# Last layer's mLSTM low-part subtractions (value and weight remainders) moved from the vector engine to GpSimd

A Trainium2 kernel in raw Bass, reviewed for correctness before it was run.

## The reference

~~~python
import math
import jax
import jax.numpy as jnp
from jax import lax
import numpy as np
D_MODEL = 1024
BATCH = 1
SEQ = 256
DEPTH = 2
GRID_W = 64
CTX_LEN = 256
N_MOD = 9
SC_WIDTH = 512
SC_KSIZE = 3
ML_HEADS = 4
ML_DQK = 128
ML_DV = 256
ML_CHUNK = 64
ML_QK_W = ML_HEADS * ML_DQK
ML_V_W = ML_HEADS * ML_DV
DA_HEADS = 4
DA_HALF = 64
DA_DV = 2 * DA_HALF
DA_QK_W = DA_HEADS * 2 * DA_HALF
DA_V_W = DA_HEADS * DA_DV
Q_BLOCK = 128
ROPE_BASE = 10000.0
FFN_HIDDEN = 2816
ALPHA = (2 * DEPTH) ** 0.25
BETA = (8 * DEPTH) ** -0.25
LN_EPS = 1e-5
kernel_name = 'hybrid_conv_mlstm_diffattn_prefix_block'
def mixer_split_sizes():
    return (SC_WIDTH, SC_WIDTH, SC_WIDTH,
            ML_QK_W, ML_QK_W, ML_V_W, ML_V_W, 4 * ML_HEADS,
            DA_QK_W, DA_QK_W, DA_V_W,
            D_MODEL, D_MODEL, D_MODEL)
def split_cols(z):
    idx = np.cumsum(mixer_split_sizes())[:-1].tolist()
    return jnp.split(z, idx, axis=-1)
def layer_norm(x, g, b):
    xf = x.astype(jnp.float32)
    mu = jnp.mean(xf, axis=-1, keepdims=True)
    var = jnp.mean(jnp.square(xf - mu), axis=-1, keepdims=True)
    return ((xf - mu) * lax.rsqrt(var + LN_EPS) * g + b).astype(x.dtype)
def rms_norm(x, g):
    xf = x.astype(jnp.float32)
    return (xf * lax.rsqrt(jnp.mean(jnp.square(xf), axis=-1, keepdims=True) + LN_EPS) * g).astype(x.dtype)
def post_norm(h, delta, g, b):
    return layer_norm(ALPHA * h + delta, g, b)
def modulate(h, shift, scale):
    return h * (1.0 + scale) + shift
def swiglu(u, w_up, w_down):
    a, v = jnp.split(u @ w_up, 2, axis=-1)
    return (jax.nn.silu(a) * v) @ w_down
def centred_depthwise_conv(z, w):
    k, ch = w.shape
    return lax.conv_general_dilated(z, w[:, None, :].astype(z.dtype), window_strides=(1,),
                                    padding=[(k // 2, k // 2)],
                                    dimension_numbers=('NWC', 'WIO', 'NWC'),
                                    feature_group_count=ch)
def axial_rope_tables(row_ids, col_ids, rot_dim):
    n_freq = rot_dim // 4
    inv = ROPE_BASE ** (-jnp.arange(n_freq, dtype=jnp.float32) / n_freq)
    ang = jnp.concatenate([row_ids[:, None] * inv, col_ids[:, None] * inv], axis=-1)
    return jnp.cos(ang), jnp.sin(ang)
def apply_rope(x, cos, sin):
    x1, x2 = jnp.split(x.astype(jnp.float32), 2, axis=-1)
    return jnp.concatenate([x1 * cos - x2 * sin, x1 * sin + x2 * cos], axis=-1).astype(x.dtype)
def to_heads(a, n_heads):
    b, t, _ = a.shape
    return a.reshape(b, t, n_heads, -1).transpose(0, 2, 1, 3)
def from_heads(a):
    b, h, t, d = a.shape
    return a.transpose(0, 2, 1, 3).reshape(b, t, h * d)
def flip_t(a):
    return jnp.flip(a, axis=2)
def mlstm_chunk_scan(q, k, v, log_i, log_f, state):
    b, h, t, _ = q.shape
    dv = v.shape[-1]
    n_chunks = t // ML_CHUNK
    def chunks(a):
        return jnp.moveaxis(a.reshape(b, h, n_chunks, ML_CHUNK, *a.shape[3:]), 2, 0)
    lower = jnp.tril(jnp.ones((ML_CHUNK, ML_CHUNK), dtype=bool))
    def step(carry, xs):
        C, n, m = carry
        qc, kc, vc, ic, fc = xs
        bcum = jnp.cumsum(fc, axis=-1)
        d_log = jnp.where(lower, bcum[..., :, None] - bcum[..., None, :] + ic[..., None, :], -jnp.inf)
        m_inter = bcum + m[..., None]
        m_t = jnp.maximum(m_inter, jnp.max(d_log, axis=-1))
        w_inter = jnp.exp(m_inter - m_t)
        s = jnp.einsum('bhtd,bhsd->bhts', qc, kc).astype(jnp.float32) * jnp.exp(d_log - m_t[..., None])
        num = w_inter[..., None] * jnp.einsum('bhtd,bhde->bhte', qc, C) + jnp.einsum('bhts,bhse->bhte', s, vc)
        den = w_inter * jnp.einsum('bhtd,bhd->bht', qc, n) + jnp.sum(s, axis=-1)
        h_out = num / jnp.maximum(jnp.abs(den), jnp.exp(-m_t))[..., None]
        b_end = bcum[..., -1]
        g_log = b_end[..., None] - bcum + ic
        m_new = jnp.maximum(b_end + m, jnp.max(g_log, axis=-1))
        a_prev = jnp.exp(b_end + m - m_new)
        kw = kc * jnp.exp(g_log - m_new[..., None])[..., None]
        C_new = a_prev[..., None, None] * C + jnp.einsum('bhsd,bhse->bhde', kw, vc)
        n_new = a_prev[..., None] * n + jnp.sum(kw, axis=2)
        return (C_new, n_new, m_new), h_out
    state, hs = lax.scan(step, state, (chunks(q), chunks(k), chunks(v), chunks(log_i), chunks(log_f)))
    return jnp.moveaxis(hs, 0, 2).reshape(b, h, t, dv), state
def mlstm_inputs(mq, mk, mv, mg):
    b, t, _ = mg.shape
    g = mg.astype(jnp.float32).reshape(b, t, 4, ML_HEADS).transpose(2, 0, 3, 1)
    gates = (g[0], g[1], jax.nn.log_sigmoid(g[2]), jax.nn.log_sigmoid(g[3]))
    return (to_heads(mq, ML_HEADS), to_heads(mk, ML_HEADS) * (ML_DQK ** -0.5), to_heads(mv, ML_HEADS), gates)
def bidir_mlstm(q, k, v, gates, state_fwd, state_bwd):
    i_f, i_b, lf_f, lf_b = gates
    h_f, st_f = mlstm_chunk_scan(q, k, v, i_f, lf_f, state_fwd)
    h_b, st_b = mlstm_chunk_scan(flip_t(q), flip_t(k), flip_t(v), flip_t(i_b), flip_t(lf_b), state_bwd)
    return h_f + flip_t(h_b), st_f, st_b
def da_heads(a):
    b, t, _ = a.shape
    return a.reshape(b, t, DA_HEADS, 2, DA_HALF).transpose(0, 2, 3, 1, 4)
def diff_attend(q, k, v, lam):
    s = jnp.einsum('bhjqd,bhjkd->bhjqk', q, k).astype(jnp.float32) * (DA_HALF ** -0.5)
    p = jax.nn.softmax(s, axis=-1)
    w = p[:, :, 0] - lam * p[:, :, 1]
    return jnp.einsum('bhqk,bhkd->bhqd', w.astype(v.dtype), v)
def diff_head_out(o, g, lam_init):
    return from_heads(rms_norm(o, g) * (1.0 - lam_init))
def token_mixer(u, uc, cos, sin, w_in, b_in, conv_w, w_sc, w_ml, w_da, w_o, lam, lam_init, da_g, need_ctx):
    (sb, scg, sx, mq, mk, mv, mo, mg, dq, dk, dv, gs, gm, gd) = split_cols(u @ w_in + b_in)
    (sbc, scc, sxc, mqc, mkc, mvc, moc, mgc, dqc, dkc, dvc, gsc, gmc, gdc) = split_cols(uc @ w_in + b_in)
    y_sc = sb * centred_depthwise_conv(scg * sx, conv_w)
    ql, kl, vl, gl = mlstm_inputs(mq, mk, mv, mg)
    qcm, kcm, vcm, gcm = mlstm_inputs(mqc, mkc, mvc, mgc)
    bsz = ql.shape[0]
    zero = (jnp.zeros((bsz, ML_HEADS, ML_DQK, ML_DV), jnp.float32),
            jnp.zeros((bsz, ML_HEADS, ML_DQK), jnp.float32),
            jnp.zeros((bsz, ML_HEADS), jnp.float32))
    hc_ml, st_f, st_b = bidir_mlstm(qcm, kcm, vcm, gcm, zero, zero)
    hl_ml, _, _ = bidir_mlstm(ql, kl, vl, gl, st_f, st_b)
    y_ml = jax.nn.sigmoid(mo) * from_heads(hl_ml).astype(mo.dtype)
    q_l = apply_rope(da_heads(dq), cos, sin)
    k_l = apply_rope(da_heads(dk), cos, sin)
    v_l = to_heads(dv, DA_HEADS)
    k_c = da_heads(dkc)
    v_c = to_heads(dvc, DA_HEADS)
    k_all = jnp.concatenate([k_l, k_c], axis=3)
    v_all = jnp.concatenate([v_l, v_c], axis=2)
    _, nh, _, t, dh = q_l.shape
    nb = t // Q_BLOCK
    q_blocks = q_l.reshape(bsz, nh, 2, nb, Q_BLOCK, dh).transpose(3, 0, 1, 2, 4, 5)
    o_blocks = lax.map(lambda qb: diff_attend(qb, k_all, v_all, lam), q_blocks)
    o_l = o_blocks.transpose(1, 2, 0, 3, 4).reshape(bsz, nh, t, DA_DV)
    y_da = diff_head_out(o_l, da_g, lam_init)
    y = (jax.nn.sigmoid(gs) * (y_sc @ w_sc) + jax.nn.sigmoid(gm) * (y_ml @ w_ml)
         + jax.nn.sigmoid(gd) * (y_da @ w_da)) @ w_o
    if not need_ctx:
        return y, None
    yc_sc = sbc * centred_depthwise_conv(scc * sxc, conv_w)
    yc_ml = jax.nn.sigmoid(moc) * from_heads(hc_ml).astype(moc.dtype)
    yc_da = diff_head_out(diff_attend(da_heads(dqc), k_c, v_c, lam), da_g, lam_init)
    yc = (jax.nn.sigmoid(gsc) * (yc_sc @ w_sc) + jax.nn.sigmoid(gmc) * (yc_ml @ w_ml)
          + jax.nn.sigmoid(gdc) * (yc_da @ w_da)) @ w_o
    return y, yc
def setup_inputs(seed: int = 0) -> dict:
    key = jax.random.key(seed)
    ks = iter(jax.random.split(key, 32))
    def nrm(shape, s):
        return jax.random.normal(next(ks), shape, jnp.float32) * s
    n_in = sum(mixer_split_sizes())
    f_off = 3 * SC_WIDTH + 2 * ML_QK_W + 2 * ML_V_W + 2 * ML_HEADS
    forget_bias = jnp.tile(jnp.linspace(3.0, 6.0, ML_HEADS, dtype=jnp.float32), 2)
    return {
        'x': nrm((BATCH, SEQ, D_MODEL), 1.0),
        'c': nrm((BATCH, D_MODEL), 1.0),
        'ctx': nrm((BATCH, CTX_LEN, D_MODEL), 1.0),
        'c_ctx': nrm((D_MODEL,), 1.0),
        'w_ada': nrm((DEPTH, D_MODEL, N_MOD * D_MODEL), 0.5 * D_MODEL ** -0.5),
        'b_ada': nrm((DEPTH, N_MOD * D_MODEL), 0.02),
        'ln_g': 1.0 + nrm((DEPTH, 3, D_MODEL), 0.02),
        'ln_b': nrm((DEPTH, 3, D_MODEL), 0.02),
        'ffn1_up': nrm((DEPTH, D_MODEL, 2 * FFN_HIDDEN), D_MODEL ** -0.5),
        'ffn1_down': nrm((DEPTH, FFN_HIDDEN, D_MODEL), BETA * FFN_HIDDEN ** -0.5),
        'ffn2_up': nrm((DEPTH, D_MODEL, 2 * FFN_HIDDEN), D_MODEL ** -0.5),
        'ffn2_down': nrm((DEPTH, FFN_HIDDEN, D_MODEL), BETA * FFN_HIDDEN ** -0.5),
        'w_in': nrm((DEPTH, D_MODEL, n_in), D_MODEL ** -0.5),
        'b_in': nrm((DEPTH, n_in), 0.02).at[:, f_off:f_off + 2 * ML_HEADS].add(forget_bias),
        'conv_w': nrm((DEPTH, SC_KSIZE, SC_WIDTH), SC_KSIZE ** -0.5),
        'w_sc': nrm((DEPTH, SC_WIDTH, D_MODEL), BETA * SC_WIDTH ** -0.5),
        'w_ml': nrm((DEPTH, ML_V_W, D_MODEL), BETA * ML_V_W ** -0.5),
        'w_da': nrm((DEPTH, DA_V_W, D_MODEL), BETA * DA_V_W ** -0.5),
        'w_o': nrm((DEPTH, D_MODEL, D_MODEL), BETA * D_MODEL ** -0.5),
        'lam_q1': nrm((DEPTH, DA_HALF), 0.1),
        'lam_k1': nrm((DEPTH, DA_HALF), 0.1),
        'lam_q2': nrm((DEPTH, DA_HALF), 0.1),
        'lam_k2': nrm((DEPTH, DA_HALF), 0.1),
        'da_norm_g': 1.0 + nrm((DEPTH, DA_DV), 0.02),
    }
def reference(x, c, ctx, c_ctx, w_ada, b_ada, ln_g, ln_b, ffn1_up, ffn1_down, ffn2_up, ffn2_down,
              w_in, b_in, conv_w, w_sc, w_ml, w_da, w_o, lam_q1, lam_k1, lam_q2, lam_k2, da_norm_g):
    n_tok = x.shape[1]
    ROWS = n_tok // GRID_W
    row_ids = jnp.repeat(jnp.arange(ROWS, dtype=jnp.float32), GRID_W)
    col_ids = jnp.tile(jnp.arange(GRID_W, dtype=jnp.float32), ROWS)
    cos, sin = axial_rope_tables(row_ids, col_ids, DA_HALF)
    h, hc = x, ctx
    for l in range(DEPTH):
        last = l == DEPTH - 1
        mods = jnp.split((jax.nn.silu(c) @ w_ada[l] + b_ada[l])[:, None, :], N_MOD, axis=-1)
        mods_c = jnp.split(jax.nn.silu(c_ctx) @ w_ada[l] + b_ada[l], N_MOD, axis=-1)
        h = post_norm(h, 0.5 * mods[2] * swiglu(modulate(h, mods[0], mods[1]), ffn1_up[l], ffn1_down[l]),
                      ln_g[l, 0], ln_b[l, 0])
        hc = post_norm(hc, 0.5 * mods_c[2] * swiglu(modulate(hc, mods_c[0], mods_c[1]), ffn1_up[l], ffn1_down[l]),
                       ln_g[l, 0], ln_b[l, 0])
        lam_init = 0.8 - 0.6 * math.exp(-0.3 * l)
        lam = (jnp.exp(jnp.sum(lam_q1[l].astype(jnp.float32) * lam_k1[l].astype(jnp.float32)))
               - jnp.exp(jnp.sum(lam_q2[l].astype(jnp.float32) * lam_k2[l].astype(jnp.float32))) + lam_init)
        y, yc = token_mixer(modulate(h, mods[3], mods[4]), modulate(hc, mods_c[3], mods_c[4]), cos, sin,
                            w_in[l], b_in[l], conv_w[l], w_sc[l], w_ml[l], w_da[l], w_o[l],
                            lam, lam_init, da_norm_g[l], not last)
        h = post_norm(h, mods[5] * y, ln_g[l, 1], ln_b[l, 1])
        h = post_norm(h, 0.5 * mods[8] * swiglu(modulate(h, mods[6], mods[7]), ffn2_up[l], ffn2_down[l]),
                      ln_g[l, 2], ln_b[l, 2])
        if not last:
            hc = post_norm(hc, mods_c[5] * yc, ln_g[l, 1], ln_b[l, 1])
            hc = post_norm(hc, 0.5 * mods_c[8] * swiglu(modulate(hc, mods_c[6], mods_c[7]), ffn2_up[l], ffn2_down[l]),
                           ln_g[l, 2], ln_b[l, 2])
    return h
_drawn_inputs = setup_inputs
def setup_inputs(seed=0):
    import zlib
    import numpy as np
    out = dict(_drawn_inputs(seed))
    spreads = {}
    factors = {'lam_q1': 3.371, 'lam_k1': 8.0, 'lam_q2': 8.0, 'lam_k2': 8.0, 'da_norm_g': 45.346}
    for name, (base, spread) in spreads.items():
        noise = np.random.default_rng([zlib.crc32(name.encode()), seed]).standard_normal(out[name].shape)
        drawn = base * np.exp(spread * noise) if base else spread * noise
        out[name] = jnp.asarray(drawn.astype(out[name].dtype))
    for name, factor in factors.items():
        out[name] = (out[name] * factor).astype(out[name].dtype)
    return out
~~~

## The kernel before

This version passed the check below.

Parts that the change does not touch are left out, as marked.

~~~python
import math
import numpy as np
import concourse.bass as bass
from concourse import mybir
F32 = mybir.dt.float32
F32R = mybir.dt.float32r
ACT = mybir.ActivationFunctionType
ALU = mybir.AluOpType
AXX = mybir.AxisListType.X
P = 128
D = 1024
KD = D // P
SEG = 256
TOK = 2 * SEG
TT = TOK // P
DEPTH = 2
FH = 2816
KF = FH // P
N_IN = 9232
MG_COL = 4608
GRID_W = 64
HEADS = 4
DQK = 128
DA_HALF = 64
ALPHA = (2 * DEPTH) ** 0.25
EPS = 1e-5
N_MOD = 9
MODT = N_MOD * KD
DOWN_K = [range(0, 6), range(6, 12), range(12, 17), range(17, 22)]
LAST_K = [range(0, 6), range(6, 12), range(12, 18), range(18, 22)]
RAW = 2
RAW_LATE = 4
SPLIT = 4
CH_UP, CH_DOWN, CH_PROJ, CH_WO = 2 * KF, 4 * KD, 52, KD
BLOCK = 4 * P
FOLDS = 8
ADA_BLOCKS = N_MOD * D // BLOCK
SEC = {"sb": 0, "cg": 4, "sx": 8, "mq": 12, "mk": 16, "mv": 20, "mo": 28,
       "dq": 36, "dk": 40, "dv": 44, "gs": 48, "gm": 56, "gd": 64}
ADA_OF = {(0, "up0"): 4, (0, "down0"): 13, (0, "up1"): 16, (1, "up0"): 25, (1, "down0"): 34}
UP_BODIES, DOWN_BODIES = KF // 2, KD // 2
ADA_UP = UP_BODIES - 2
ADA_BEGIN = {(0, "up0"): 1, (0, "up1"): 2, (1, "up0"): 2}
ADA_DOWN = {0: 3, 1: 2}
PEELED = 4
ADA_STEP = {0: 0, 1: 1, 2: 2, 4: 3}
assert ADA_OF[1, "up0"] + ADA_UP == ADA_OF[1, "down0"] == DEPTH * ADA_BLOCKS - ADA_DOWN[1]
NORMS = 3 * DEPTH
LAG = (0, 0, 2, 4)
SLABS = [(b, j) for half in (0, 1) for j in range(4) for b in (half, half + 2)]
STAGE_WHOLE = (1, 8, 9)
SLABS_BESIDE = {1: (10,), 2: (11,), 3: (12,), 4: (13,), 5: (14, 15)}
STAGE_SPLITS = [i for i in range(len(SLABS)) if i not in STAGE_WHOLE]
EARLY_SPLITS = sum(i < 8 for i in STAGE_SPLITS)
STATS_AFTER, SPREAD_AFTER = 2, 4
CENTRED_WO = (3, 4, 0, 1, 2, 5, 6, 7)
POOL_TILES = (4, 5, 6)
DEFERRED = 5
PAIRED = {6: range(0, 3)}
WIDE = SEG + 2
ITEM = [[0], [1], [2, 3], [4, 5], [6, 7]]
ITEM_OF = [0, 1, 2, 2, 3, 3, 4, 4]
CTX, LAT = (0, slice(0, SEG)), (1, slice(SEG, TOK))
FIRST_ITEMS = [(order, item) for items in ((0, 1, 2), (3, 4)) for order in (0, 1) for item in items]
FIRST_TILES = [(order, k) for ks in (range(0, KD // 2), range(KD // 2, KD)) for order in (0, 1) for k in ks]
# ... lines 66 to 110 left out
GATES_BEHIND = (8, 8, 9, 12, 13)
def proj_order(layer):
# ... lines 113 to 117 left out
        order += [("gates", part) for part, behind in enumerate(GATES_BEHIND) if behind == n]
    order += [("sx", 1), ("sb", 1), ("ml_gates", 0), ("cg", 2)]
    fill = [("dq", 0), ("sx", 2), ("sb", 2), ("cg", 3), ("dk", 0),
            ("dq", 1), ("sx", 3), ("sb", 3), ("dk", 1), ("mo", 0),
            ("dq", 2), ("mo", 1), ("mo", 2), ("mo", 3), ("dk", 2),
            ("dq", 3), ("mo", 4), ("mo", 5), ("dk", 3), ("mo", 6)]
    for h in range(HEADS):
        if layer == DEPTH - 1:
            ahead = h + 1 < HEADS
            order += [("ml_v", h)] * (h == 0) + [("ml_s", h, s) for s in range(TT)] + [("ml_p", h)] + fill[0:3]
            order += [("qk_high", h + 1)] * ahead + fill[3:4] + [("ml_n", h, 2), ("ml_n", h, 3)]
            order += [("qk_low", h + 1), ("ml_v", h + 1)] * ahead + fill[4:5]
            order += [("ml_h", h, 2), ("ml_h", h, 3), ("ml_t", h)]
            del fill[0:5]
            continue
        order += [("ml_v", h)] * (h == 0) + [("ml_s", h, s) for s in range(TT)] + [("ml_p", h)] + fill[0:2]
        order += [("ml_n", h, 0), ("ml_n", h, 1)] + fill[2:3] + [("qk_high", h + 1)] * (h + 1 < HEADS)
        order += [("ml_h", h, 0), ("ml_n", h, 2), ("ml_h", h, 1), ("ml_n", h, 3)] + fill[3:4]
        order += [("qk_low", h + 1), ("ml_v", h + 1)] if h + 1 < HEADS else []
        order += [("ml_h", h, 2), ("ml_h", h, 3), ("ml_t", h)] + fill[4:5]
        del fill[0:5]
    order += [("rope", 0), ("rope", 4), ("mo", 7), ("rope", 1), ("rope", 5), ("ysplit", 0), ("ysplit", 1)]
    order += [("dv", 0), ("rope", 2), ("rope", 6), ("ysplit", 2), ("ysplit", 3)]
    order += [("dv", 1), ("rope", 3), ("rope", 7), ("ysplit", 4), ("ysplit", 5)]
    order += [("dv", 2), ("q_high", 0), ("dv", 3), ("k_high", 0), ("q_low", 0), ("k_low", 0), ("ysplit", 6), ("ysplit", 7)]
    return order
def evacuation_order(order, layer, vector):
    order = list(order)
    for h in range(HEADS):
        if layer == DEPTH - 1:
            s3 = order.index(("ml_s", h, 3))
            parts = [("ml_p", h, 0), ("ml_p", h, 1)]
            if vector:
                order[s3:s3 + 4] = [order[s3 + 2], order[s3], order[s3 + 3]] + parts
            else:
                order[s3:s3 + 3] = [order[s3 + 2], parts[0], order[s3], parts[1]]
        elif vector:
            n0 = order.index(("ml_n", h, 0))
            order[n0 - 1:n0 + 2] = order[n0:n0 + 2] + order[n0 - 1:n0]
    return order
ORDERS = [proj_order(layer) for layer in range(DEPTH)]
ROPES = [step[1] for step in ORDERS[0] if step[0] == "rope"]
EVAC_ENGINE = {"mq": "act", "mk": "dve", "mv": "dve", "cg": "act", "sx": "dve", "sb": "dve",
               "mo": "act", "dv": "dve", "dq": "act", "dk": "act"}
VALUES = {"mv": 0, "dv": 3}
VALUE_TILES = (("mv", 0, 2), ("mv", 4, 4), ("mv", 2, 2), ("dv", 0, 4))
GATE_COLS = 16
VALUE_WIDTH = [n * P + (GATE_COLS if group == 0 else 0) for group, (_, _, n) in enumerate(VALUE_TILES)]
X_ONLY = {"cg", "sx", "sb", "mq", "mo", "dq"}
def proj_plan(order):
    plan, r, n, a, d = {}, 0, 0, 0, 0
    for step in order:
        if step[0] in EVAC_ENGINE:
            plan[step] = (r, n, a, d)
            r += 1
            n += 1
            a += EVAC_ENGINE[step[0]] == "act"
            d += EVAC_ENGINE[step[0]] == "dve"
    assert n == CH_PROJ
    return plan, r, a, d
def attention_units(layer):
    tiles = range(2 if layer == DEPTH - 1 else 0, TT)
    return [(head, t, range(2 if t < 2 else 4)) for head in range(HEADS) for t in tiles], 16 * layer
def units_of_head(layer):
    return len(attention_units(layer)[0]) // HEADS
def head_parts(layer, p):
    parts = {}
    for head in range(1, HEADS):
        first = 4 * (head - 1)
        if layer == DEPTH - 1:
            parts[first] = [("q_high", head)]
            parts[first + 1] = [("q_low", head), ("k_high", head)]
            parts[first + 2] = [("k_low", head)]
            continue
        for t in range(TT):
            parts.setdefault(first + t, []).append(("q_high", head, t))
            parts.setdefault(first + t + 1, []).append(("q_low", head, t))
        parts.setdefault(first + 1, []).append(("k_high", head))
        parts.setdefault(first + 2, []).append(("k_low", head))
    return parts.get(p, [])
def gate_order(layer):
    units = len(attention_units(layer)[0])
    every = 2 * KD // units
    order = []
    for p in range(2 * KD):
# ... lines 203 to 217 left out
        if p == 0 and every == 1:
            order.append(("scores", 0))
        if every == 1 or p % 4 > 1:
            order += head_parts(layer, p)
    last = [("outputs", units - 1), ("rms", 0)]
# ... lines 223 to 229 left out
GATE_ORDERS = [gate_order(layer) for layer in range(DEPTH)]
GATE_KN = {"gs": KD, "gm": KD, "gd": KD, "sc": 4, "ml": 8, "da": 4}
GATE_CHUNKS = [[step for step in order if step[0] in GATE_KN] for order in GATE_ORDERS]
# ... lines 233 to 235 left out
PLANS, PROJ_R, PROJ_A, PROJ_D = zip(*(proj_plan(order) for order in ORDERS))
NTH_PROJ = {v[1]: k for k, v in PLANS[0].items()}
FIRST_ML = sum(step[0] in EVAC_ENGINE for step in ORDERS[0][:ORDERS[0].index(("ml_s", 0, 0))])
BESIDE_ML = range(FIRST_ML - 3, FIRST_ML + 5 * HEADS)
assert [NTH_PROJ[n] for n in (FIRST_ML - 5, FIRST_ML - 4)] == [("mv", 10), ("mv", 11)] and FIRST_ML % 4 == 3
FIRST_AFTER = (0, 1, 3, 5)
X_FIRST = ORDERS[0][4:ORDERS[0].index(("mk", 0))]
PROJ_BANK = [n % (2 if n in BESIDE_ML else 4) for n in range(CH_PROJ)]
assert all(n % 4 == v[1] % 4 for n, v in NTH_PROJ.items() if v[0] in VALUES)
assert all(PLANS[layer][step][0] == n for layer in range(DEPTH) for n, step in NTH_PROJ.items())
def value_width(c):
    step = NTH_PROJ.get(c)
    if step is None or step[0] not in VALUES or VALUE_WIDTH[VALUES[step[0]] + step[1] // 4] == BLOCK:
        return None
    return VALUE_WIDTH[VALUES[step[0]] + step[1] // 4]
SCORE_ML = (6, 7, 2, 3)
NUMERATOR = ((6, 7), (2, 3))
# ... lines 253 to 263 left out
BASES, CHUNKS = bases()
def last_chunks(n):
    return BASES[(n - 1) // 3, "down0" if n % 3 == 1 else "down1"][0] + 4 * KD - 4
APART = {last_chunks(n) + q: (n, q) for n in range(1, NORMS) if not is_wo(n) for q in range(4)}
LATE = BASES[DEPTH - 1, "gate"][0]
assert LATE % RAW == 0
FIRST_SLOT = {2: RAW_LATE, 3: RAW_LATE + 1}
def raw_place(base, c, i=0, step=0):
# ... lines 272 to 280 left out
    return (slot, 16 * (before + (r - LATE) // RAW_LATE + 1) + 16 * step // RAW_LATE * i,
            r - RAW_LATE + 1 + step * i)
def segments(s, n, t0):
    if n == 0:
        found = [(max(s * P, t0), TOK)]
# ... lines 286 to 292 left out
KEYS = {("f", 0): [0], ("f", 1): [0, 1], ("f", 2): [0, 1, 2], ("f", 3): [0, 1, 2, 3],
        ("b", 0): [0, 1], ("b", 1): [1], ("b", 2): [0, 1, 2, 3], ("b", 3): [0, 1, 3]}
def build(nc, x, c, ctx, c_ctx, w_ada, b_ada, ln_g, ln_b, ffn1_up, ffn1_down, ffn2_up, ffn2_down,
# ... lines 296 to 298 left out
    def at(name, shape, dtype, offset=None):
        size = int(np.prod(shape[1:])) * 4
        if offset is None:
            offset = spot[0]
            spot[0] += (size + 31) // 32 * 32
# ... lines 304 to 312 left out
    fold_out = nc.dram_tensor("fold_out", (P, 2 * BLOCK), F32)
# ... lines 314 to 347 left out
    KB = 1024
# ... lines 349 to 469 left out
    ps = [nc.alloc_psum_tensor(f"ps{i}", [P, 512], F32) for i in range(8)]
    mean_of, spread_of = (ps[6], ps[4]), (ps[7], ps[5])
    LAST_DOWN = (4, 5)
    OUT_BANKS = ((2, 3), (4, 1))
    def sem(name):
        return nc.alloc_semaphore(name)
# ... lines 476 to 558 left out
    HALF_ROWS = (slice(0, DA_HALF), slice(DA_HALF, P))
# ... lines 560 to 566 left out
    def query_place(layer, head):
        return t0_of(layer) if layer == DEPTH - 1 and head % 2 else 0
    def pw_hi(n, s, b, e):
        if n == 0 and s == 0:
            return ada_round[:, b:e]
# ... lines 572 to 593 left out
    SCORE_BANK, TURN_BANK, OUT_BANK = 4, 6, 7
    TURN_O_BANK = (6, 7, 4, 5)
# ... lines 596 to 612 left out
    SIGMOIDS = ("gs", "gm", "gd")
    def as_rows(a):
        return a.rearrange("(r p) -> r p", p=P)
    VECTOR_ROWS = [(as_rows(c_ctx), 3, 60, 8), (c.rearrange("a (r p) -> (a r) p", p=P), 3, 68, 8)]
# ... lines 617 to 798 left out
    def _(pe):
# ... lines 800 to 820 left out
        def slab(i, es=range(2)):
# ... lines 822 to 839 left out
            elif n is not None:
                m.then_inc(stage_used, 1)
        def turn_sums(half):
            pe.wait_ge(ada_copied, half + 1)
            for t in range(4):
                m = pe.matmul(ps[5 + 2 * half][:, 8 * t:8 * t + 8], ada_row[:, t * P:(t + 1) * P], con[0:16, 1024:1032],
# ... lines 846 to 853 left out
        def ada_columns(block):
            pe.wait_ge(fold_done, block - 3)
            pe.wait_ge(ada_ev, block)
            pe.transpose(ps[4][:, 0:P], fold[:, 0, :], ident).then_inc(ada_turned, 1)
        def chunk(r, slot, bank, parts, cols_of, first=True, last=True, ready=None, signal=chunk_used,
                  after_k=None, then=None):
            pe.wait_ge(lo_done, r + 1)
# ... lines 861 to 1183 left out
        def ml_numerator(layer, head, t):
# ... lines 1185 to 1187 left out
            u = HEADS * layer + head
            pe.wait_ge(pv_split, 9 * u + 5 if t < 2 else 9 * (u + 1))
            if t > first + 1:
                pe.wait_ge(hsum_ready, nth_out(layer, head, t) - 1)
# ... lines 1192 to 1307 left out
    def _(act):
# ... lines 1309 to 1652 left out
        def ml_values(layer, head):
            act.wait_ge(evac_dve, BASES[layer, "proj"][2] + PLANS[layer]["mv", 11][3] + 1)
            if head:
                act.wait_ge(num_ready, nth_out(layer, head - 1, TT - 1) + 1)
            act.activation(vaug_hi[:, :, :], vaug[:, :, head, :], ACT.Copy).then_inc(pv_high, 1)
        def ml_weights(layer, head, half=None):
            act.wait_ge(s_ready, TT * (HEADS * layer + head + 1))
            for s in range(TT) if half is None else (2 * half, 2 * half + 1):
                for n in range(2):
                    act.wait_ge(pw_ready, 8 * (HEADS * layer + head) + 2 * s + n + 1)
                    for b, e in segments(s, n, t0_of(layer))[0]:
                        m = act.activation(pw_hi(n, s, b, e), pw[:, n, s, b:e], ACT.Copy)
                    m.then_inc(pv_high, 1)
        def ml_high(layer, head):
            base, a0, d0 = BASES[layer, "proj"]
# ... lines 1668 to 1740 left out
        def gated_chunk(layer, step):
# ... lines 1742 to 1745 left out
            if z_first:
                act.wait_ge(z_sum, KD * layer + k + 1)
                act.activation(z_hi[:, k, t0:TOK], gate_temp(step)[:, t0:TOK], ACT.Copy).then_inc(z_hi_done, 1)
            ahead(base, n, kn=(GATE_CHUNKS[layer] + [("gs", 0)] * 4)[n + SPLIT][0] in ("sc", "da") and 4 or KD)
            if kind in SIGMOIDS:
                act.wait_ge(chunk_used, base + n + 1)
# ... lines 1752 to 1770 left out
        def mixer(layer):
            t0 = t0_of(layer)
            for step in evacuation_order(ORDERS[layer], layer, vector=False):
                if step[0] == "mq" and layer == DEPTH - 1:
                    continue
# ... lines 1776 to 1781 left out
                elif step[0] == "ml_s":
                    ml_scores(layer, *step[1:])
                elif step[0] in ("ml_v", "ml_p"):
                    (ml_values if step[0] == "ml_v" else ml_weights)(layer, *step[1:])
                elif step[0] == "qk_high":
                    ml_high(layer, step[1])
# ... lines 1788 to 1869 left out
            first_high(q, True)
        for n, a in enumerate((lam_q1, lam_k1, lam_q2, lam_k2)):
            act.dma_start(lam_in[:, :, n, :], a.rearrange("l d -> (l d)").partition_broadcast(P)
                          .rearrange("p (l d) -> p l d", l=DEPTH)).then_inc(lam_landed, 16)
        for order in range(2):
            modulate(0, order, range(KD // 2, KD))
        act.wait_ge(lam_dot, 1)
        act.activation(lam_e[:, :, :], lam_e[:, :, :], ACT.Exp).then_inc(lam_exp, 1)
        silu_table()
        act.wait_ge(zeroed, 2)
        for layer in range(DEPTH):
            for q in range(4):
                act.dma_start(gate_bias[32 * q:32 * q + 4, layer:layer + 1],
                              b_in[layer, MG_COL + 4 * q:MG_COL + 4 * q + 4].rearrange("(p a) -> p a", a=1)
                              ).then_inc(gate_in, 16)
        for layer in range(DEPTH):
            up(layer, 0)
            down(layer, 0)
            mixer(layer)
            up(layer, 1)
            down(layer, 1)
        act.wait_ge(ln_inverse, segs_before(3 * DEPTH) + 1)
        act.wait_ge(mean_taken, 1)
        act.activation(scr[0][:, :], ps[OUT_BANKS[0][0]][:, :], ACT.Identity, scale=stat[:, 0, 6:7], bias=small[:, 1:2]
                       ).then_inc(tail_scaled, 1)
    @block.gpsimd
    def _(pool):
        def late_sums(n):
            for order, (_, seg) in enumerate(seg_order(n)):
                for k in POOL_TILES:
                    own = branch_index(n, k, order)
                    pool.wait_ge(evac_dve, branch_done(n, k, order))
                    if k > POOL_TILES[0]:
                        pool.wait_ge(rest_added, rests_before(n) + len(POOL_TILES) * order + k - POOL_TILES[0])
                    a = h[:, k - 1, seg] if k == pivot_tiles(n) + 1 else scr[5][:, seg]
                    pool.tensor_tensor(scr[5][:, seg], a, h[:, k, seg], ALU.add).then_inc(rest_added, 1)
                    pool.wait_ge(ln_sq, squares_before(n) + own + 1)
                    pool.wait_ge(ln_added, added_before(n) + own - 1)
                    pool.tensor_tensor(scr[2][:, seg], scr[2][:, seg], scr[1][:, seg], ALU.add).then_inc(ln_added, 1)
        def whole_tiles(n):
            s, seg = seg_order(n)[0]
            pool.wait_ge(cols_mod, n + 1)
            for k in ITEM[3] + ITEM[4]:
                pool.wait_ge(ln_xn, xn_count(n, 0, k))
                pool.wait_ge(u_ready, u_count(n, 0, 0) - 2 + ITEM_OF[k])
                m = pool.tensor_scalar(u32_of(n, k), h[:, k, seg], mod_a[:, k, s:s + 1], mod_b[:, k, s:s + 1],
                                       ALU.mult, ALU.add)
                if k == ITEM[ITEM_OF[k]][-1]:
                    m.then_inc(u_whole_done, 1)
        def fold_sums(first, count):
            for block in range(first, first + count):
                pool.wait_ge(fold_landed, 16 * (block - 3))
                for step, n in enumerate((4, 2)):
                    pool.tensor_tensor(fold[:, 0:n, :], fold[:, 0:n, :], fold[:, n:2 * n, :], ALU.add
                                       ).then_inc(fold_half, 1)
                    pool.wait_ge(fold_half, 2 * (block - 4) + step + 1)
                pool.tensor_tensor(fold[:, 0, :], fold[:, 0, :], fold[:, 1, :], ALU.add).then_inc(fold_done, 1)
        def first_u():
            pool.wait_ge(evac_act, 4)
            pool.wait_ge(evac_dve, 4)
            for nth, (order, item) in enumerate(FIRST_ITEMS):
                s, seg = seg_order(0)[order]
                if order == 0 and item in (0, 3):
                    pool.wait_ge(first_mod, 2 if item else 1)
                for k in ITEM[item]:
                    if s or k % 4:
                        m = pool.tensor_scalar(u_first[:, k, seg], h[:, k, seg], mod_a[:, k, s:s + 1],
                                               mod_b[:, k, s:s + 1], ALU.mult, ALU.add)
                if nth:
                    m.then_inc(u_first_done, 1)
        first_u()
        for layer in range(DEPTH):
            fold_sums(ADA_OF[layer, "up0"], ADA_UP)
            fold_sums(ADA_OF[layer, "down0"], ADA_DOWN[layer])
            pool.wait_ge(chunk_used, BASES[layer, "down0"][0] + 4 * KD)
            pool.memset(gate_rows[:, :, :], 0.0).then_inc(rows_cleared, 1)
            pool.wait_ge(ng_steps, 3 * layer + 2)
            pool.tensor_tensor(neg_g[32:64, :], gt[2][0:32, :], neg_g[0:32, :].bitcast(F32), ALU.subtract)
            pool.tensor_tensor(neg_g[96:128, :], gt[6][64:96, :], neg_g[64:96, :].bitcast(F32), ALU.subtract
                               ).then_inc(ng_steps, 1)
            late_sums(3 * layer + 2)
            if layer == 0:
                whole_tiles(2)
                fold_sums(ADA_OF[0, "up1"], ADA_UP)
        pool.wait_ge(up_spread, 2)
        for n in range(CH_UP):
            own = scr[n % 4 // 2 + (2 if n % 2 else 0)][:, SEG:TOK]
            pool.wait_ge(up_moved, n + 1)
            pool.tensor_tensor(own, own, inverse_std, ALU.mult).then_inc(up_scaled, 1)
        pool.wait_ge(rows_landed, 32)
        pool.wait_ge(tail_scaled, 1)
        pool.tensor_tensor(y_out[:, 0, 0:512], shift_row[:, 0:512], scr[0][:, :], ALU.add).then_inc(tail_ready, 1)
    @block.vector
    def _(dve):
        chain = [0]
        def link(ins):
            chain[0] += 1
            ins.then_inc(dve_chain, 1)
            dve.wait_ge(dve_chain, chain[0])
        def mark(ins):
            chain[0] += 1
            ins.then_inc(dve_chain, 1)
            return chain[0]
        def after(value):
            dve.wait_ge(dve_chain, value)
        def split(r, slot, place, kn=KD, width=None):
            dve.wait_ge(hi_done, r + 1)
            wait(dve, chunk_used, split_room(r))
            hi, lo, whole = split_views(r, slot, place[0], kn, width)
            dve.tensor_tensor(lo, whole, hi.bitcast(F32), ALU.subtract).then_inc(lo_done, 1)
        def ahead(base, c, i=0, step=0, kn=KD, width=None):
            r = base + c + SPLIT
# ... lines 1982 to 1993 left out
        def stage_low(n):
            hi, lo = stage_parts(n)
            dve.wait_ge(stage_hi_done, n + 1)
            dve.tensor_tensor(lo, stage[:, STAGE_SPLITS[n], :], hi.bitcast(F32), ALU.subtract).then_inc(stage_lo_done, 1)
        def first_low(q, second):
            hi, lo, whole = split_views(q, q, raw_place(q, 0)[0], KD)
            dve.wait_ge(*((hi_done, q + 1) if second else (first_hi, q + 1)))
            dve.tensor_tensor(first_half(lo, second), first_half(whole, second), first_half(hi, second).bitcast(F32),
                              ALU.subtract).then_inc(lo_done if second else first_lo, 1)
        place_x((1,))
        stage_low(0)
# ... lines 2005 to 2024 left out
        link(dve.tensor_copy(cs_parts[:, :, 12:14], cs[:, :, :]))
        dve.tensor_tensor(cs_parts[:, :, 14:16], cs[:, :, :], cs_parts[:, :, 12:14].bitcast(F32), ALU.subtract
                          ).then_inc(cs_split, 1)
        dve.memset(res_g[:, :], ALPHA)
# ... lines 2029 to 2043 left out
        def lambdas():
            dve.wait_ge(lam_exp, 1)
            for layer in range(DEPTH):
                lam_init = 0.8 - 0.6 * math.exp(-0.3 * layer)
                link(dve.tensor_tensor(neg_lam[:, layer:layer + 1], lam_e[:, layer, 1:2], lam_e[:, layer, 0:1], ALU.subtract))
                link(dve.tensor_scalar(neg_lam[:, layer:layer + 1], neg_lam[:, layer:layer + 1], -lam_init, None, ALU.add))
        def copy_sums(half):
            dve.wait_ge(ada_summed, half + 1)
            dve.tensor_copy(ada_row[:, :], ps[4 + 2 * half][0:16, :]).then_inc(ada_copied, 1)
        def first_columns(half):
            dve.wait_ge(ada_done, half + 1)
            own = slice(half, 4, 2)
            link(dve.tensor_tensor(mods[:, 0:16, :].rearrange("p (b t) s -> p b t s", b=4)[:, own],
                                   ps[5 + 2 * half][:, 0:32].rearrange("p (t b s) -> p b t s", t=4, b=4)[:, own],
                                   cols[:, 0, 0:16].rearrange("p (b t) -> p b t", b=4)[:, own].unsqueeze(3)
                                   .to_broadcast([P, 2, 4, 2]), ALU.add))
            ks = slice(4 * half, 4 * half + 4)
            dve.tensor_copy(mod_b[:, ks, :], mods[:, ks, :])
            link(dve.tensor_scalar(mod_a[:, ks, :], mods[:, KD + 4 * half:KD + 4 * half + 4, :], 1.0, None, ALU.add))
            dve.engine_nop().then_inc(first_mod, 1)
        def first_whole(k):
# ... lines 2065 to 2086 left out
        def low_half(n, order, item):
# ... lines 2088 to 2098 left out
            else:
                whole = u32(n, item)[:, :].rearrange("p (k t) -> p k t", k=2)
            dve.tensor_tensor(u_lo[:, k, seg], whole, u_hi[:, k, seg].bitcast(F32), ALU.subtract).then_inc(u_ready, 1)
        def scaled_low(n, item):
            ks = ITEM[item]
            dve.wait_ge(u_hi_done, u_count(n, 0, ks[0]))
            for k in ks:
                m = dve.scalar_tensor_tensor(u_lo[:, k, 0:SEG], h[:, k, SEG:TOK], mod_a[:, k, 1:2],
                                             u_hi[:, k, 0:SEG].bitcast(F32), ALU.mult, ALU.subtract)
            m.then_inc(u_ready, 1)
        def extra_columns():
            a, b = (v[:, :, SEG:SEG + 2] for v in (u_hi, u_lo))
            dve.tensor_scalar(a[:, :, 0], mod_a[:, :, 1], -1.0, None, ALU.mult)
            link(dve.tensor_copy(a[:, :, 1], mod_b[:, :, 1]))
            dve.scalar_tensor_tensor(b[:, :, 0], mod_a[:, :, 1], -1.0, a[:, :, 0].bitcast(F32), ALU.mult, ALU.subtract)
            dve.tensor_tensor(b[:, :, 1], mod_b[:, :, 1], a[:, :, 1].bitcast(F32), ALU.subtract).then_inc(extra_ready, 1)
        def over(a, n):
            return a.unsqueeze(1).to_broadcast([P, n, SEG])
        def centre(n, ks):
            t = slice(norm_t0(n), TOK)
            dve.wait_ge(ln_pivot_out, n)
            for k in ks:
                dve.tensor_tensor(h[:, k, t], h[:, k, t], scr[3][:, t], ALU.subtract).then_inc(ln_cent, 1)
        def add_squares(n, ks, order=0):
            for k in ks:
# ... lines 2124 to 2148 left out
        def variance(n, order):
# ... lines 2150 to 2152 left out
            link(dve.tensor_tensor(own[:, 4:6], own[:, 0:2], own[:, 0:2], ALU.mult))
            dve.tensor_tensor(own[:, 2:4], own[:, 2:4], own[:, 4:6], ALU.subtract).then_inc(ln_var, 1)
        def inverse(n, order):
            dve.wait_ge(ln_std, segs_before(n) + order + 1)
            dve.reciprocal(stat[:, order, 6:8], stat[:, order, 4:6]).then_inc(ln_inverse, 1)
        def take_mean(n, order, k0, k1):
# ... lines 2159 to 2161 left out
            return mark(dve.tensor_tensor(h[:, k0:k1, seg], h[:, k0:k1, seg], over(mean_of[order][:, seg], k1 - k0),
                                          ALU.subtract))
        def scaled(n, order, item):
            _, seg = seg_order(n)[order]
# ... lines 2166 to 2214 left out
        def up(layer, f):
# ... lines 2216 to 2282 left out
            def deferred_low(p, e):
                dve.wait_ge(g_hi_done, g0 + p + 1)
                dve.tensor_tensor(g_lo[:, p, lat], scr[2 + e][:, lat], g_hi[:, p, lat].bitcast(F32),
                                  ALU.subtract).then_inc(g_ready, 1)
            if n == DEFERRED:
                dve.wait_ge(up_spread, 1)
# ... lines 2289 to 2421 left out
        def split_y(y, src, hi, lo, k, t0):
            dve.wait_ge(y_hi_done, y + 1)
            dve.tensor_tensor(lo[:, k, t0:TOK], src[:, t0:TOK], hi[:, k, t0:TOK].bitcast(F32),
                              ALU.subtract).then_inc(y_ready, 1)
        def proj(layer, step):
            kind, i = step
# ... lines 2428 to 2466 left out
        def values(layer, step):
# ... lines 2468 to 2480 left out
            for t in range(TT):
# ... lines 2482 to 2485 left out
                if kind == "mv":
                    dst, n = vaug[:, t, tile // 2:(tile + tiles) // 2, 0:2 * P], tiles // 2
                else:
                    dst, n = dav[:, t, :, :], HEADS
# ... lines 2490 to 2509 left out
        def gates(layer, part):
            raw_g, lf, ln1, ia, la = gt[1], gt[2], gt[3], gt[4], gt[5]
            ones, fsum, gmax, top = gt[6], gt[7], gt[2], gt[0]
            if part == 0:
                dve.memset(vaug[:, :, :, 256:257], 1.0)
                dve.memset(vaug[:, :, :, 257:258], 0.0)
                dve.wait_ge(gate_act, 5 * layer + 1)
                link(dve.tensor_scalar(ln1[64:128, :], raw_g[64:128, :], -1.0, None, ALU.mult))
                dve.tensor_tensor(ln1[64:128, :], raw_g[64:128, :], ln1[64:128, :], ALU.max).then_inc(gate_abs, 1)
                link(dve.tensor_scalar(lf[64:128, :], raw_g[64:128, :], 0.0, None, ALU.min))
            elif part == 1:
                dve.wait_ge(gate_act, 5 * layer + 2)
                link(dve.tensor_tensor(lf[64:128, :], lf[64:128, :], ln1[64:128, :], ALU.subtract))
                dve.tensor_copy(ia[0:32, :], raw_g[0:32, :])
                flip(ia[32:64, :], raw_g[32:64, :])
                dve.tensor_copy(la[0:32, :], lf[64:96, :])
                link(flip(la[32:64, :], lf[96:128, :]))
            elif part == 2:
# ... lines 2528 to 2535 left out
                link(dve.tensor_tensor_scan(fsum[0:64, :], ones[0:64, :], la[0:64, :], 0.0, ALU.mult, ALU.add))
                link(dve.tensor_tensor(ia[0:64, :], ia[0:64, :], fsum[0:64, :], ALU.subtract))
                link(dve.tensor_tensor_scan(gmax[0:64, :], ones[0:64, :], ia[0:64, :], -3.0e38, ALU.mult, ALU.max))
            elif part == 3:
# ... lines 2540 to 2545 left out
        def ml_scores(layer, head, s):
            t0 = t0_of(layer)
            u = HEADS * layer + head
            for n in range(2):
                found, diag = segments(s, n, t0)
                dve.wait_ge(e_ready, 8 * u + 2 * s + n + 1)
                dve.wait_ge(s_ready, 4 * u + s + 1)
                for b, e in found:
                    m = dve.tensor_tensor(pw[:, n, s, b:e], xt[:, n, b:e], ps[SCORE_ML[s]][:, b:e], ALU.mult)
                if diag is not None:
                    link(m)
                    own = pw[:, n, s, s * P:(s + 1) * P]
                    m = dve.tensor_tensor(own, own, (mask_f, mask_b)[n], ALU.mult)
                m.then_inc(pw_ready, 1)
        def ml_numerator(layer, head, t):
            first = t0_of(layer) // P
            if t < first:
                return
            if head == 0 and t == first:
                dve.wait_ge(gate_act, 5 * layer + 5)
            nt, num = nth_out(layer, head, t), [ps[b] for b in NUMERATOR[t % 2]]
            dve.wait_ge(num_ready, nt + 1)
            for n in range(2):
                m = dve.tensor_scalar(small[:, 12 + n:13 + n], num[n][:, 256:257], -1.0, None, ALU.mult)
            link(m)
            for n in range(2):
                row = 32 * n + head
                m = dve.scalar_tensor_tensor(small[:, 6 + n:7 + n], small[:, 12 + n:13 + n],
                                             em[:, t, row:row + 1], num[n][:, 256:257], ALU.max, ALU.max)
            link(m)
            link(dve.reciprocal(small[:, 8:10], small[:, 6:8]))
            if nt >= 2:
                dve.wait_ge(h_turned, nt - 1)
            link(dve.tensor_scalar(hf[:, :], num[0][:, 0:256], small[:, 8:9], None, ALU.mult))
            dve.scalar_tensor_tensor(hs[:, t % 2, :], num[1][:, 0:256], small[:, 9:10], hf[:, :],
                                     ALU.mult, ALU.add).then_inc(hsum_ready, 1)
        def ml_values(layer, head):
            dve.wait_ge(pv_high, 9 * (HEADS * layer + head) + 1)
            dve.tensor_tensor(vaug_low[:, :, head, :], vaug[:, :, head, :], vaug_hi[:, :, :].bitcast(F32), ALU.subtract
                              ).then_inc(pv_split, 1)
        def ml_weights(layer, head, half=None):
            for s in range(TT) if half is None else (2 * half, 2 * half + 1):
                for n in range(2):
                    dve.wait_ge(pv_high, 9 * (HEADS * layer + head) + 2 * s + n + 2)
                    for b, e in segments(s, n, t0_of(layer))[0]:
                        m = dve.tensor_tensor(pw_low[:, n, s, b:e], pw[:, n, s, b:e], pw_hi(n, s, b, e).bitcast(F32),
                                              ALU.subtract)
                    m.then_inc(pv_split, 1)
        def ml_low(layer, head):
            t = slice(t0_of(layer), TOK)
            dve.wait_ge(qk_high, HEADS * layer + head + 1)
            q_hi, k_hi = ml_rounded(head)
            dve.tensor_tensor(qt_low[:, head, t], qt[:, head, t], q_hi[:, t].bitcast(F32), ALU.subtract)
            dve.tensor_tensor(kt_low[:, head, :], kt[:, head, :], k_hi[:, :].bitcast(F32), ALU.subtract
                              ).then_inc(qk_ready, 1)
        def queries_low(layer, head, t=None):
            cols_of, done, n = query_tiles(layer, head, t)
            place = slice(cols_of.start - query_place(layer, head), cols_of.stop - query_place(layer, head))
            dve.wait_ge(q_high, done)
            for j, own in enumerate(HALF_ROWS):
                for rows_of in HALF_ROWS:
                    m = dve.tensor_tensor(qs[rows_of, j, 1, place], dqk[own, head, cols_of],
                                          qs[own, j, 0, place].bitcast(F32), ALU.subtract)
            m.then_inc(q_ready, n)
        def keys_low(layer, head):
            dve.wait_ge(k_high, HEADS * layer + head + 1)
            for j, own in enumerate(HALF_ROWS):
                m = dve.tensor_tensor(keys_of(head, j)[HALF_ROWS[1 - j], :], dqk[own, 4 + head, :],
                                      keys_of(head, j)[own, :].bitcast(F32), ALU.subtract)
            m.then_inc(k_ready, 1)
        def maxima(layer, v):
# ... lines 2617 to 2650 left out
        def attention_low(layer):
# ... lines 2652 to 2658 left out
            def low(head):
                dve.wait_ge(yda_h, 4 * layer + head + 1)
                dve.tensor_tensor(yda_lo[:, head, t0:TOK], yda_whole[:, head, t0:TOK],
                                  yda_hi[:, head, t0:TOK].bitcast(F32), ALU.subtract).then_inc(yda_ready, 1)
            whole(0)
            whole(1)
# ... lines 2665 to 2670 left out
        def gated_chunk(layer, step):
            kind, k = step
            base, a0, d0 = BASES[layer, "gate"]
            n, t = GATE_CHUNKS[layer].index(step), slice(t0_of(layer), TOK)
            kn = (GATE_CHUNKS[layer] + [("gs", 0)] * 4)[n + SPLIT][0] in ("sc", "da") and 4 or KD
            if kind in SIGMOIDS:
                ahead(base, n, kn=kn)
# ... lines 2678 to 2700 left out
            for own in (k - 1, k) if last else (k,):
                dve.wait_ge(z_hi_done, KD * layer + own + 1)
                dve.tensor_tensor(z_lo[:, own, t], gate_temp((kind, own))[:, t], z_hi[:, own, t].bitcast(F32),
                                  ALU.subtract).then_inc(z_ready, 1)
            if last:
                ahead(base, n - 1)
            if last or z_first:
                ahead(base, n)
        def mixer(layer):
            t0 = t0_of(layer)
            for step in evacuation_order(ORDERS[layer], layer, vector=True):
                if step[0] == "mq" and layer == DEPTH - 1:
                    continue
# ... lines 2714 to 2721 left out
                elif step[0] == "gates":
                    gates(layer, step[1])
                elif step[0] in ("ml_v", "ml_p"):
                    (ml_values if step[0] == "ml_v" else ml_weights)(layer, *step[1:])
                elif step[0] == "qk_low":
                    ml_low(layer, step[1])
# ... lines 2728 to 2878 left out
def constants():
# ... lines 2880 to 2890 left out
    out[:, 512:768] = np.tile(np.cos(ang), (4, 1))
    out[:, 768:1024] = np.where(row % 64 < 32, -1.0, 1.0) * np.tile(np.sin(ang), (4, 1))
    out[0:16, 1024:1032] = np.kron(np.eye(4), np.tile(np.eye(2), (2, 1)))
    return out
_INS = ["x", "c", "ctx", "c_ctx", "w_ada", "b_ada", "ln_g", "ln_b", "ffn1_up", "ffn1_down", "ffn2_up",
        "ffn2_down", "w_in", "b_in", "conv_w", "w_sc", "w_ml", "w_da", "w_o", "lam_q1", "lam_k1", "lam_q2",
        "lam_k2", "da_norm_g"]
def kernel(**inputs):
# ... lines 2899 to 2902 left out
    for name in _INS + ["consts"]:
        a = constants() if name == "consts" else np.ascontiguousarray(inputs[name])
        arrays[f"in_{name}"] = a
        args.append(nc.dram_tensor(f"in_{name}", a.shape, mybir.dt.from_np(a.dtype), kind="ExternalInput").ap())
    args.append(nc.dram_tensor("out_0", (1, SEG, D), F32, kind="ExternalOutput").ap())
# ... lines 2908 to 2911 left out
~~~

## The change

In the last layer the vector engine is busy during the mLSTM heads, while GpSimd is idle between the gate work and the late norm sums. The change moves the subtractions that form `vaug_low` and `pw_low` onto GpSimd, in a new `rests(head)` routine with the same `pv_high` waits and `pv_split` increments. The vector engine's last-layer order drops its `ml_v` and `ml_p` steps, and layer 0 keeps them there. The scalar and tensor engines keep their schedules and counts.

~~~diff
--- before.py
+++ after.py
@@ -141,17 +141,16 @@
     order += [("dv", 1), ("rope", 3), ("rope", 7), ("ysplit", 4), ("ysplit", 5)]
     order += [("dv", 2), ("q_high", 0), ("dv", 3), ("k_high", 0), ("q_low", 0), ("k_low", 0), ("ysplit", 6), ("ysplit", 7)]
     return order
 def evacuation_order(order, layer, vector):
-    order = list(order)
+    order = [step for step in order if layer < DEPTH - 1 or not vector or step[0] not in ("ml_v", "ml_p")]
     for h in range(HEADS):
         if layer == DEPTH - 1:
             s3 = order.index(("ml_s", h, 3))
-            parts = [("ml_p", h, 0), ("ml_p", h, 1)]
             if vector:
-                order[s3:s3 + 4] = [order[s3 + 2], order[s3], order[s3 + 3]] + parts
+                order[s3], order[s3 + 1] = order[s3 + 1], order[s3]
             else:
-                order[s3:s3 + 3] = [order[s3 + 2], parts[0], order[s3], parts[1]]
+                order[s3:s3 + 3] = [order[s3 + 2], ("ml_p", h, 0), order[s3], ("ml_p", h, 1)]
         elif vector:
             n0 = order.index(("ml_n", h, 0))
             order[n0 - 1:n0 + 2] = order[n0:n0 + 2] + order[n0 - 1:n0]
     return order
@@ -1893,8 +1892,20 @@
         act.activation(scr[0][:, :], ps[OUT_BANKS[0][0]][:, :], ACT.Identity, scale=stat[:, 0, 6:7], bias=small[:, 1:2]
                        ).then_inc(tail_scaled, 1)
     @block.gpsimd
     def _(pool):
+        def rests(head):
+            base = 9 * (HEADS * (DEPTH - 1) + head)
+            pool.wait_ge(pv_high, base + 1)
+            pool.tensor_tensor(vaug_low[:, :, head, :], vaug[:, :, head, :], vaug_hi[:, :, :].bitcast(F32), ALU.subtract
+                               ).then_inc(pv_split, 1)
+            for s in range(TT):
+                for n in range(2):
+                    pool.wait_ge(pv_high, base + 2 * s + n + 2)
+                    for b, e in segments(s, n, t0_of(DEPTH - 1))[0]:
+                        m = pool.tensor_tensor(pw_low[:, n, s, b:e], pw[:, n, s, b:e], pw_hi(n, s, b, e).bitcast(F32),
+                                               ALU.subtract)
+                    m.then_inc(pv_split, 1)
         def late_sums(n):
             for order, (_, seg) in enumerate(seg_order(n)):
                 for k in POOL_TILES:
                     own = branch_index(n, k, order)
@@ -1946,8 +1957,11 @@
             pool.wait_ge(ng_steps, 3 * layer + 2)
             pool.tensor_tensor(neg_g[32:64, :], gt[2][0:32, :], neg_g[0:32, :].bitcast(F32), ALU.subtract)
             pool.tensor_tensor(neg_g[96:128, :], gt[6][64:96, :], neg_g[64:96, :].bitcast(F32), ALU.subtract
                                ).then_inc(ng_steps, 1)
+            if layer == DEPTH - 1:
+                for head in range(HEADS):
+                    rests(head)
             late_sums(3 * layer + 2)
             if layer == 0:
                 whole_tiles(2)
                 fold_sums(ADA_OF[0, "up1"], ADA_UP)
@@ -2582,10 +2596,10 @@
         def ml_values(layer, head):
             dve.wait_ge(pv_high, 9 * (HEADS * layer + head) + 1)
             dve.tensor_tensor(vaug_low[:, :, head, :], vaug[:, :, head, :], vaug_hi[:, :, :].bitcast(F32), ALU.subtract
                               ).then_inc(pv_split, 1)
-        def ml_weights(layer, head, half=None):
-            for s in range(TT) if half is None else (2 * half, 2 * half + 1):
+        def ml_weights(layer, head):
+            for s in range(TT):
                 for n in range(2):
                     dve.wait_ge(pv_high, 9 * (HEADS * layer + head) + 2 * s + n + 2)
                     for b, e in segments(s, n, t0_of(layer))[0]:
                         m = dve.tensor_tensor(pw_low[:, n, s, b:e], pw[:, n, s, b:e], pw_hi(n, s, b, e).bitcast(F32),
~~~

## The check

The check is the build for the chip, then a run in the instruction-level simulator with its race detector on. The run must end, and the outputs must be finite and agree with the reference within bounds. The ways it can end:

A. it passes
B. a data race: two accesses to the same memory (SBUF, PSUM or DRAM) that nothing orders, a PSUM bank conflict among them
C. a semaphore race: a wait that different increments can meet, or an increment or clear that is not ordered with a wait and can change what the wait sees
D. deadlock or hang: instructions wait on each other for ever, whether the build finds the cycle, the simulator stops, or the run times out
E. NaN or inf turns up in an output or on the way
F. wrong values: finite, but they differ from the reference by more than the check allows
G. a read of memory that was never written or still holds another tile's data, or an access out of bounds
H. the build refuses the kernel: no space, an operand or instruction that the hardware rules do not allow, or a check of the builder such as low-precision accumulation
I. the chip stops the program with an error

## The review, before the run

**Order lists.** For the last layer on the vector engine, the filter removes every `ml_v` and `ml_p`. After `("ml_s", h, 3)` the next entry is then the first fill step. The swap gives fill0, `ml_s` 3, fill1, which is the old order without the two halves. The scalar list is not filtered and still becomes fill0, `("ml_p", h, 0)`, `ml_s` 3, `("ml_p", h, 1)`. In layer 0, `ml_p` is always a 2-tuple, so the shorter `ml_weights(layer, head)` signature fits.

**Counts.** Per head, act raises `pv_high` once in `ml_values` and eight times in `ml_weights`. `rests` waits for base+1, then base+2 to base+9 in the same s, n order. It raises `pv_split` 1+8 = 9 times. Layer 0 ends at 36 on the vector engine, and GpSimd runs from 37 to 72. The PE's last-layer waits `9 * (u + 1)` are 45, 54, 63 and 72. Two engines now raise `pv_split`, but GpSimd's first increment needs `pv_high` 37. Act raises that only after layer 1's `mv` 11 evacuation, which follows all of layer 0 on the vector engine. No wait can be met by the wrong increment.

**`pw` reuse (least trusted place).** The vector engine no longer reads `pw` for `pw_low`, so the next head's overwrite in `ml_scores` now has to be ordered after GpSimd's reads. It runs `ml_n` for t = 2 and 3 first, with `dve.wait_ge(num_ready, nt + 1)`. The PE raises `num_ready` after waiting on `pv_split` 9(u+1), so all GpSimd reads of `pw` for that head are over. Act's own reads of `pw` are covered by the same chain through `pv_high`.

**`vaug_hi`, `pw_hi`, `pw_low`.** For heads after the first, act's `ml_values` waits for the previous head's last numerator before it rewrites `vaug_hi`. That numerator followed all nine GpSimd increments. GpSimd's first wait for the next head comes after that same activation, so `pw_low` is not overwritten while the PE reads it. `vaug_low` has a separate region per head.

**Inputs.** `vaug`, its two extra columns included, is ordered by `evac_dve` → act → `pv_high`. `pw` is ordered by `pw_ready` → act → `pv_high`.

**PSUM.** Numerators reuse the score banks 6, 7, 2 and 3. The PE's wait on 9(u+1) still implies every `pw_ready` of the head, so the vector engine's score reads are finished. The PE no longer learns through this wait that fill1 was evacuated. Later projections already need that before the numerator, since fill3 reuses fill1's bank, so a separate wait must exist.

**Segments.** With t0 = 256, `segments` gives every s and n one non-empty range, so `m` is always fresh and one increment covers the whole write.

**Deadlock.** GpSimd reaches `rests` after its `neg_g` work, which the heads need anyway. Its next task, `late_sums(5)`, belongs to the norm after the output projection, so nothing needed earlier is queued behind `rests`. `rests` waits only on act, and act's waits do not depend on the same head's numerator.

**Operands.** All operands are SBUF views that act and the vector engine already used. The Trainium skill's GPSIMD Engine Reference forbids PSUM operands, and none appears here. Its warning about one Pool instruction reading partitions another core has just written does not apply: no `rests` instruction reads an earlier one's output. `neg_g` already shows a GpSimd subtraction into a tensor that is read back through `.bitcast(F32)`. The arithmetic is the same subtraction.

**Remaining doubt.** The SBUF overlays are not shown. GpSimd can write head 0's `vaug_low` while the vector engine is still on `sb` 1. Act has by then evacuated `cg` 2, so the PE is past that chunk. A fault would need a short-lived vector scratch under `vaug_low`, and no visible line suggests one.

Chances: A 81, B 9, C 2, D 3, E 1, F 1, G 1, H 2, I 0.
Forecast: A

## The result

The version failed with a data race.

~~~text
RaceCondition: Serialization hazard (Pool instruction with Q7 core 0 reading SBUF partitions 64-79 then Pool instruction with Q7 core 4 reading SBUF partitions 64-79): the earlier instruction is Pool instruction #137 and engine Pool is only synchronized with Pool instructions through #135 when the current instruction issues; two Q7 cores both reading, or both writing, the same 16 SBUF partitions at the same time can corrupt data and hang the Pool engine (seen on trn2 hardware). Make the Pool engine wait for the earlier instruction's completion before it issues the current one.
Earlier instruction:
I-17538 :  PL TensorTensor out=[dt.float32r@neg_g_111_set+49152:[[512, 32], [1, 512]]] in=[dt.float32@gt6_131_set+32768:[[512, 32], [1, 512]], dt.float32@neg_g_111_set+32768:[[512, 32], [1, 512]]] op=AluOpType.subtract  update:S[ng_steps]++1
Current instruction:
I-17540 :  PL TensorTensor wait:S[pv_high]>=37 out=[dt.float32r@vaug_low_108_set:[[4128, 128], [1032, 4], [1, 258]]] in=[dt.float32@vaug_107_set:[[4128, 128], [1032, 4], [1, 258]], dt.float32@vaug_hi_109_set:[[1032, 128], [1, 1032]]] op=AluOpType.subtract  update:S[pv_split]++1
~~~

## The repair

A later version passed the same check. Against the failing version:

~~~diff
--- before.py
+++ after.py
@@ -1953,18 +1953,19 @@
             fold_sums(ADA_OF[layer, "up0"], ADA_UP)
             fold_sums(ADA_OF[layer, "down0"], ADA_DOWN[layer])
             pool.wait_ge(chunk_used, BASES[layer, "down0"][0] + 4 * KD)
             pool.memset(gate_rows[:, :, :], 0.0).then_inc(rows_cleared, 1)
             pool.wait_ge(ng_steps, 3 * layer + 2)
             pool.tensor_tensor(neg_g[32:64, :], gt[2][0:32, :], neg_g[0:32, :].bitcast(F32), ALU.subtract)
             pool.tensor_tensor(neg_g[96:128, :], gt[6][64:96, :], neg_g[64:96, :].bitcast(F32), ALU.subtract
                                ).then_inc(ng_steps, 1)
             if layer == DEPTH - 1:
+                pool.wait_ge(ng_steps, 3 * layer + 3)
                 for head in range(HEADS):
                     rests(head)
             late_sums(3 * layer + 2)
             if layer == 0:
                 whole_tiles(2)
                 fold_sums(ADA_OF[0, "up1"], ADA_UP)
         pool.wait_ge(up_spread, 2)
         for n in range(CH_UP):
             own = scr[n % 4 // 2 + (2 if n % 2 else 0)][:, SEG:TOK]
~~~

## Why

**The fault.** It lies at the join between two pieces of GpSimd work. Just before the new loop stand two older subtractions on 32 partitions each:

`pool.tensor_tensor(neg_g[96:128, :], gt[6][64:96, :], neg_g[64:96, :].bitcast(F32), ALU.subtract).then_inc(ng_steps, 1)`

is the second of them, and the tool's earlier instruction. Its output offset 49152 is 96 × 512 and its input offsets 32768 are 64 × 512, so it reads partitions 64–95 and writes 96–127. The current instruction waits for `S[pv_high]>=37`, which is 9 × (4 × 1 + 0) + 1. It is therefore the first instruction of `rests(0)` in the last layer, the `vaug_low` subtraction over all 128 partitions.

The message says which core serves what. In the 32-partition instruction, Q7 core 0 reads partitions 64–79. In the 128-partition instruction, core 4 reads those same partitions. Both belong to Pool, but Pool's program order does not hold one core back for another. Core 4 can begin `rests(0)` while core 0 is still reading for `neg_g`.

An order could have come only from the wait `pool.wait_ge(pv_high, base + 1)`. Act raises 37 in `ml_values(1, 0)`. For head 0 that function waits only on `evac_dve` for `mv` 11, because the `num_ready` wait stands under `if head:`. That `evac_dve` wait is for a projection result. The tool confirms that nothing behind it orders the `neg_g` step: Pool "is only synchronized with Pool instructions through #135", and the `neg_g` subtraction is #137.

In the version before, the next Pool work after `neg_g` was `late_sums`, whose first wait is `pool.wait_ge(evac_dve, branch_done(n, k, order))`. That version passed, so by then the `neg_g` step was ordered. The change put Pool work into the gap.

The two `neg_g` subtractions do not collide with each other. The first touches partitions 0–63 and the second 64–127. Within `rests` every operand spans 128 partitions from partition 0, so each core keeps the same 16.

**The repair.** It adds one line ahead of the loop: `pool.wait_ge(ng_steps, 3 * layer + 3)`. Pool waited for 3·layer + 2 before the two subtractions, and the second raises the semaphore by one. The new wait is for 6 in the last layer, that is, for the second subtraction's own completion. No `rests` instruction issues until then.

This is a cure. It makes the engine wait for the real completion, as the message asks. The increment is raised by an instruction already issued on the same engine, so the wait cannot deadlock. One wait before the loop is enough, since no 32-partition instruction follows inside it.

The edits to `evacuation_order`, the dropped `half` argument of `ml_weights`, and the counts of `pv_high` and `pv_split` have nothing to do with the fault. The repair leaves them all as they were.

**Not settled.** The run stopped at the first hazard. By the same mapping, the `neg_g` writes to 32–63 and 96–127 could also meet writes of other cores in `rests(0)`; no message shows this. That the first `neg_g` subtraction is also finished at 6 is inferred from the repaired version passing. Instruction I-17539, between the two reported, is not shown.

## On a chip

It can fail there, by the tool's message: two Q7 cores both reading the same 16 SBUF partitions at the same time "can corrupt data and hang the Pool engine (seen on trn2 hardware)". The Trainium skill's GPSIMD Engine Reference supports the premise that consecutive Pool instructions are no barrier between cores, but it describes only stale reads across cores; the harm from two reads rests on the message. No chip run of this kernel is shown.

## The review in hindsight

The step that went wrong is this: "Its warning about one Pool instruction reading partitions another core has just written does not apply: no `rests` instruction reads an earlier one's output." It looked only inside `rests`, and only for a read after a write. The join between `neg_g` and the first `rests` instruction was not examined for Pool against Pool.

The review also wrote that `neg_g` is work "which the heads need anyway". That was taken as comfort against deadlock, but it says nothing about the first `rests` instruction. That one needs only `pv_high` 37, and the visible `ml_values` at head 0 waits on `evac_dve` alone. No shown line put the `neg_g` completion before it.

The code gave a sign before any run. `neg_g[96:128, :]` is computed from partitions 64–95, so whichever core does the work must touch partitions that are not its own on at least one side. The next instruction covers all 128 partitions, so another core touches the same ones, with no wait on `ng_steps` between. The exact rule about two reads appears only in the tool's message; the missing barrier between cores was on the page the review cited.

B got 9, and the places named as doubtful, `pw` reuse and the SBUF overlays, were not where it failed.

## What to carry to other kernels

When work moves onto GpSimd, check each new instruction against the Pool instructions before and after it that no wait orders, not only against other engines. Where the start partition changes, or input and output start at different partitions, different Q7 cores can touch the same 16 partitions, and program order does not separate them. A wait on the earlier instruction's own completion semaphore does; a wait on some other engine's progress counts only if that progress depends on the completion of the earlier Pool instruction.
